# A change to a kernel

A Trainium2 kernel in Tile. Each change is traced through the code before it is run; then its result is given, and at the end why.

## The inputs

From the reference program:

~~~python
D_MODEL = 1024
BATCH = 1
SEQ = 256
DEPTH = 2
GRID_W = 64
CTX_LEN = 256
EPS = 1e-6
N_MOD = 9
D_FF = 2816
CONV_A_W = 256
CONV_A_K = 3
SGU_W = 256
SGU_GROUPS = 4
SGU_GROUP_W = SGU_W // SGU_GROUPS
CHUNK = 128
DA_HEADS = 4
DA_HEAD_DIM = 64
DA_W = DA_HEADS * 2 * DA_HEAD_DIM
ROPE_BASE = 10000.0
ROPE_NF = DA_HEAD_DIM // 4
Q_BLOCK = 128
CONF_W = 256
CONF_K = 31
N_BRANCH = 4
A_OFF = 0
B_OFF = A_OFF + 3 * CONV_A_W
Q_OFF = B_OFF + 2 * SGU_W
K_OFF = Q_OFF + DA_W
V_OFF = K_OFF + DA_W
D_OFF = V_OFF + DA_W
G_OFF = D_OFF + 2 * CONF_W
IN_COLS = G_OFF + N_BRANCH * D_MODEL
kernel_name = "hybrid_gated_mixers_dit_block"
_drawn_inputs = setup_inputs
def setup_inputs(seed: int = 0) -> dict:
    key = jax.random.key(seed)
    ks = iter(jax.random.split(key, 32))
    def nrm(shape, scale):
        return scale * jax.random.normal(next(ks), shape, jnp.float32)
    L, D = DEPTH, D_MODEL
    return {
        "x": nrm((BATCH, SEQ, D), 1.0),
        "c": nrm((BATCH, D), 1.0),
        "ctx": nrm((BATCH, CTX_LEN, D), 1.0),
        "c_ctx": nrm((D,), 1.0),
        "w_ada": nrm((L, D, N_MOD * D), 0.5 * D ** -0.5),
        "b_ada": nrm((L, N_MOD * D), 0.02),
        "norm_g": 1.0 + nrm((L, 3, D), 0.02),
        "ffn1_w1": nrm((L, D, D_FF), D ** -0.5),
        "ffn1_w3": nrm((L, D, D_FF), D ** -0.5),
        "ffn1_w2": nrm((L, D_FF, D), D_FF ** -0.5),
        "ffn2_w1": nrm((L, D, D_FF), D ** -0.5),
        "ffn2_w3": nrm((L, D, D_FF), D ** -0.5),
        "ffn2_w2": nrm((L, D_FF, D), D_FF ** -0.5),
        "w_in": nrm((L, D, IN_COLS), D ** -0.5),
        "conv_a_w": nrm((L, CONV_A_K, CONV_A_W), CONV_A_K ** -0.5),
        "w_a_out": nrm((L, CONV_A_W, D), CONV_A_W ** -0.5),
        "sgu_w": nrm((L, SGU_GROUPS, CHUNK, CHUNK), CHUNK ** -0.5),
        "sgu_b": nrm((L, SGU_GROUPS, CHUNK), 0.02),
        "w_b_out": nrm((L, SGU_W, D), SGU_W ** -0.5),
        "lam_p": nrm((L, 4, DA_HEAD_DIM), 0.1),
        "subln_g": 1.0 + nrm((L, 2 * DA_HEAD_DIM), 0.02),
        "w_c_out": nrm((L, DA_W, D), DA_W ** -0.5),
        "conf_dw": nrm((L, CONF_K, CONF_W), CONF_K ** -0.5),
        "conf_db": nrm((L, CONF_W), 0.02),
        "conf_ln_g": 1.0 + nrm((L, CONF_W), 0.02),
        "conf_ln_b": nrm((L, CONF_W), 0.02),
        "w_d_out": nrm((L, CONF_W, D), CONF_W ** -0.5),
        "w_o": nrm((L, D, D), D ** -0.5),
        "final_g": 1.0 + nrm((D,), 0.02),
    }
def setup_inputs(seed=0):
    import zlib
    import numpy as np
    out = dict(_drawn_inputs(seed))
    spreads = {}
    factors = {'norm_g': 4.042,
     'sgu_b': 41.232,
     'lam_p': 8.0,
     'subln_g': 64.0,
     'conf_db': 55.934,
     'conf_ln_g': 64.0,
     'conf_ln_b': 64.0,
     'final_g': 7.633}
    for name, (base, spread) in spreads.items():
        noise = np.random.default_rng([zlib.crc32(name.encode()), seed]).standard_normal(out[name].shape)
        drawn = base * np.exp(spread * noise) if base else spread * noise
        out[name] = jnp.asarray(drawn.astype(out[name].dtype))
    for name, factor in factors.items():
        out[name] = (out[name] * factor).astype(out[name].dtype)
    return out
~~~

## The kernel

This version passes the check below. Parts that the changes do not touch are left out, as marked.

~~~python
import itertools
from contextlib import ExitStack
import numpy as np
import concourse.bass as bass
import concourse.tile as tile
from concourse import mybir
from concourse._compat import with_exitstack
from concourse.masks import make_identity
F32 = mybir.dt.float32
F32R = mybir.dt.float32r
BF16 = mybir.dt.bfloat16
I32 = mybir.dt.int32
AF = mybir.ActivationFunctionType
ALU = mybir.AluOpType
PSUM = bass.MemoryType.PSUM
P = 128
D = 1024
KD = D // P
SEQ = 256
T = 2 * SEQ
DEPTH = 2
D_FF = 2816
KF = D_FF // P
CW = 256
CONF_K = 31
PAD = CONF_K // 2
HEADS = 4
EPS = 1e-6
NRAW, NW, NA = 6, 3, 36
NMM, NT2 = 3, 5
AHEAD, KEEP_LATE, ADA_LATE = 33, 200, 100
BACK, FRONT = 4, 3
JOIN = 2
HK = 3
DLAG = 2
LAG = 2
WARM = 20
LOADS = 3
ADA_FROM = 3
CONV = {1: 10, 2: 12}
SUBS = ((0, 8), (8, 16), (16, 22))
GC = float(np.sqrt(2.0 / np.pi))
LAM_INIT = [0.8 - 0.6 * float(np.exp(-0.3 * l)) for l in range(DEPTH)]
X_ = slice(0, SEQ)
C_ = slice(SEQ, T)
ALL = slice(0, T)
def f32(ap):
    return ap.bitcast(F32)
@with_exitstack
def backbone(ctx: ExitStack, tc: tile.TileContext, a: dict, out: bass.AP):
    nc = tc.nc
    pin = [False]
    class Engine:
        def __init__(self, e):
            self.e = e
        def __getattr__(self, name):
            f = getattr(self.e, name)
            if not pin[0]:
                return f
            def g(*x, **y):
                return tc.keep_in_program_order(f(*x, **y))
            return g
    V, S, G, PE, SP = (Engine(e) for e in (nc.vector, nc.scalar, nc.gpsimd, nc.tensor, nc.sync))
    cst = ctx.enter_context(tc.tile_pool(name="cst", bufs=1))
    act = ctx.enter_context(tc.tile_pool(name="act", bufs=1))
    wts = ctx.enter_context(tc.tile_pool(name="wts", bufs=1))
    tmp = ctx.enter_context(tc.tile_pool(name="tmp", bufs=1))
    sml = ctx.enter_context(tc.tile_pool(name="sml", bufs=1))
    psm = ctx.enter_context(tc.tile_pool(name="psm", bufs=NMM, space=PSUM))
    psx = ctx.enter_context(tc.tile_pool(name="psx", bufs=7 - NMM, space=PSUM))
    pst = ctx.enter_context(tc.tile_pool(name="pst", bufs=1, space=PSUM))
    n_ = [0]
    def nm(s):
        n_[0] += 1
        return f"{s}_{n_[0]}"
    def T2(dt=F32, tag="t2", bufs=NT2):
        return tmp.tile([P, T] if dt is not BF16 else [P, 2, T], dt, tag=tag, bufs=bufs, name=nm(tag))
    def A2(dt=F32R):
        return act.tile([P, T], dt, tag="a2", bufs=NA, name=nm("a2"))
    def HL(n):
        if 2 * n > T:
            return A2(), A2()
        t = A2()
        return t[:, :n], t[:, n:2 * n]
    def small(shape, dt=F32, tag="s", bufs=4):
        return sml.tile(shape, dt, tag=tag, bufs=bufs, name=nm(tag))
    def pmm():
        return psm.tile([P, T], F32, tag="mm", name=nm("mm"))
    def pax():
        return psx.tile([P, T], F32, tag="ax", name=nm("ax"))
    def pstat():
        return pst.tile([P, T], F32, tag="st", name=nm("st"))
    mhalf = cst.tile([P, 4], F32, name="mhalf")
    G.memset(mhalf, -0.5)
    s32 = cst.tile([P, KD, 32], F32, name="s32")
    G.memset(s32, 0.0)
    ident = cst.tile([P, P], F32, name="ident")
    make_identity(nc, ident)
    ones = cst.tile([P, 1], F32, name="ones")
    G.memset(ones, 1.0)
    cs = cst.tile([P, KD, 2], F32, name="cs")
    SP.dma_start(cs, a["cs"])
    XS = [act.tile([P, KD, SEQ], F32, tag=f"X{s}", bufs=1, name=f"X{s}") for s in range(2)]
    for s in range(2):
        for k in range(0, KD, KD // 2):
            SP.dma_start(XS[s][:, k:k + KD // 2, :], a["xT"][s][:, k:k + KD // 2, :])
    def X(m, c):
        return XS[c.start // SEQ][:, m, :]
    late = []
    def cload(name, shape, now=False):
        t = cst.tile(shape, F32, name=f"c_{name}")
        if now:
            G.dma_start(t, a[name])
        else:
            late.append((t, a[name]))
        return t
    b_ada = cload("b_ada", [P, DEPTH, 72, 2], True)
    norm_g = cload("norm_g", [P, DEPTH, 3, KD, 2], True)
    final_g = cload("final_g", [P, KD])
    rope = cload("rope", [P, 2, SEQ])
    conv_a = cload("conv_a", [P, DEPTH, 2, 3])
    conf_dw = cload("conf_dw", [P, DEPTH, 2, CONF_K])
    conf_v = cload("conf_v", [P, DEPTH, 3, 2])
    subln = cload("subln", [P, DEPTH])
    th = small([P, KD, 2], tag="sc")
    S.activation(th, cs, AF.Tanh, scale=0.5)
    V.tensor_scalar(th, th, 0.5, 0.5, ALU.mult, ALU.add)
    V.tensor_tensor(s32[:, :, 0:2], th, cs, ALU.mult)
    s_b = cst.tile([P, 2, D], F32, name="s_b")
    def late_loads():
        SP.dma_start(s_b, a["cs_b"])
        for t, src in late + list(zip(sgu_b, (a["sgu_b"][l] for l in range(DEPTH)))):
            SP.dma_start(t, src)
    def silu_b():
        for s in range(2):
            for o in range(0, D, T):
                th = T2()
                S.activation(th, s_b[:, s, o:o + T], AF.Tanh, scale=0.5)
                V.tensor_scalar(th, th, 0.5, 0.5, ALU.mult, ALU.add)
                V.tensor_tensor(s_b[:, s, o:o + T], th, s_b[:, s, o:o + T], ALU.mult)
    sgu_b = [cst.tile([P, 2, P], F32, name=f"sgub{l}") for l in range(DEPTH)]
    nlam = cst.tile([P, DEPTH], F32, name="nlam")
    sg = cst.tile([P, DEPTH], F32, name="sg")
    def constants():
        pin[0] = True
        lam_p = T2().rearrange("p (l i d) -> p l i d", l=DEPTH, i=4)
        G.dma_start(lam_p, a["lam_p"])
        lt = T2()[:, :DEPTH * 128].rearrange("p (l i d) -> p l i d", l=DEPTH, i=2)
        V.tensor_tensor(lt, lam_p[:, :, 0::2, :], lam_p[:, :, 1::2, :], ALU.mult)
        ls = small([P, DEPTH, 2], tag="ls", bufs=1)
        V.tensor_reduce(ls, lt, mybir.AxisListType.X, ALU.add)
        S.activation(ls, ls, AF.Exp)
        V.tensor_tensor(nlam, ls[:, :, 1], ls[:, :, 0], ALU.subtract)
        for l in range(DEPTH):
            V.tensor_scalar(nlam[:, l:l + 1], nlam[:, l:l + 1], -LAM_INIT[l], None, ALU.add)
            V.tensor_scalar(sg[:, l:l + 1], subln[:, l:l + 1], 1 - LAM_INIT[l], None, ALU.mult)
        pin[0] = False
    mods = [cst.tile([P, 72, 2], F32, name=f"mod{l}") for l in range(DEPTH)]
    nrm_a = [[cst.tile([P, KD, 2], F32, name=f"na{l}{i}") for i in range(3)] for l in range(DEPTH)]
    nrm_b = lambda l, i: mods[l][:, 3 * i * KD:(3 * i + 1) * KD, :]
    gate = [[cst.tile([P, KD, 2], F32, name=f"gt{l}{i}") for i in range(3)] for l in range(DEPTH)]
    def raw_load(src, n, ahead=AHEAD):
        r = wts.tile([P, 1024], F32, tag="raw", bufs=NRAW, name=nm("raw"))
        with tc.high_priority(offset=ahead):
            SP.dma_start(r[:, :n], src)
        return r
    class Weights(list):
        wide = 1024
    def split_to(hi, lo, r, o, n, prio=AHEAD, eng=None):
        with tc.high_priority(offset=prio):
            S.copy(hi[:, :n], r[:, o:o + n])
            step = T if eng is None else SEQ
            for q in range(0, n, step):
                e = min(n, q + step)
                (eng or V).tensor_tensor(lo[:, q:e], r[:, o + q:o + e], f32(hi[:, q:e]), ALU.subtract)
        return hi, lo
    def split(r, o, n, eng=None, prio=AHEAD):
        hi = wts.tile([P, 1024], F32R, tag="whi", bufs=NW, name=nm("whi"))
        lo = wts.tile([P, 1024], F32R, tag="wlo", bufs=NW, name=nm("wlo"))
        return Weights([split_to(hi, lo, r, o, n, prio, eng)])
    kept = {}
    def half_tiles(r, prio):
        w = Weights(split_to(A2(), A2(), r, x, T, prio) for x in range(0, 1024, T))
        w.wide = T
        return w
    def keep(key, src, n=2048):
        for o in range(0, n, 1024):
            r = raw_load(src[:, o:o + 1024], 1024)
            kept.setdefault(key, []).append(half_tiles(r, -KEEP_LATE))
    def pair(key, src, pinned=False):
        if key in kept:
            return kept[key]
        rs = [raw_load(src[:, o:o + 1024], 1024) for o in (0, 1024)]
        pin[0] = pinned
        ws = [split(r, 0, 1024) for r in rs]
        pin[0] = False
        return ws
    def mm3(ps, lhs, rhs, start, stop):
        (lh, ll), (rh, rl) = lhs, rhs
        PE.matmul(ps, lh, rh, start=start, stop=False)
        PE.matmul(ps, lh, rl, start=False, stop=False)
        PE.matmul(ps, ll, rh, start=False, stop=stop)
    def wk(w, k, n=P):
        i, o = divmod(k * n, w.wide)
        return tuple(x[:, o:o + n] for x in w[i])
    def cols(t, c):
        return t[0][:, c], t[1][:, c]
    def mods_ready(l, j, k):
        i, what = divmod(j, 3)
        v = mods[l][:, j * KD + k.start:j * KD + k.stop, :]
        if what == 1:
            V.scalar_tensor_tensor(nrm_a[l][i][:, k, :], v, 1.0, norm_g[:, l, i, k, :], ALU.add, ALU.mult)
        elif what == 2:
            V.tensor_scalar(gate[l][i][:, k, :], v, 1.0 if i == 1 else 0.25, None, ALU.mult)
    def ada_steps(l, js):
        for j in js:
            for k in range(KD):
                m = j * KD + k
                r = raw_load(a["w_ada"][l, m // 2][:, m % 2 * D:(m % 2 + 1) * D], D)
                with tc.high_priority(offset=-ADA_LATE):
                    for s in range(2):
                        junk = T2(BF16)
                        V.tensor_tensor_reduce(out=junk.rearrange("p a b -> p (a b)"),
                                               in0=r, in1=s_b[:, s, :], scale=1.0,
                                               scalar=0.0, op0=ALU.mult, op1=ALU.add,
                                               accum_out=mods[l][:, m, s:s + 1])
                yield
            v = mods[l][:, j * KD:(j + 1) * KD, :]
            V.tensor_tensor(v, v, b_ada[:, l, j * KD:(j + 1) * KD, :], ALU.add)
            mods_ready(l, j, slice(0, KD))
    def first_load(k):
        r = [A2(F32) for _ in range(4)]
        for x in range(4):
            SP.dma_start(r[x], a["w_ada0"][k][:, x * T:(x + 1) * T])
        return r, raw_load(a["ffn_a0"][k], 768, 0)
    def ada_first(k, r):
        ps = pax()
# ... lines 238 to 252 left out
        mods_ready(0, 1, slice(k, k + 1))
    def rsqrt(v, n):
        y = small([P, n], tag=f"ry{n}")
        G.tensor_tensor(y, v, mhalf[:, :n], ALU.pow)
        return y
    def bcast(ps, col):
        PE.matmul(ps, col.to_broadcast([P, P]), ident, start=True, stop=True)
    sq_acc = {}
    def square_in(m, c):
        key = c.start
        if key not in sq_acc:
            sq_acc[key] = tmp.tile([P, SEQ], F32, tag="ssq", bufs=2, name=nm("ssq"))
            S.activation(sq_acc[key], X(m, c), AF.Square)
            return
        sq = T2()
# ... lines 268 to 272 left out
    rms_out = []
    def rms(c, acc=None):
        if acc is None:
            acc = sq_acc.pop(c.start)
        nt = (c.stop - c.start) // P
        ps = pstat()
        for t in range(nt):
            PE.matmul(ps[:, t:t + 1], acc[:, t * P:(t + 1) * P], ones, start=True, stop=True)
        v = small([P, nt], tag="ms")
        V.tensor_scalar(v, ps[:, :nt], 1.0 / D, EPS, ALU.mult, ALU.add)
        y = rsqrt(v, nt)
        yield
        pb = pax()
        for t in range(nt):
            bcast(pb[:, t * P:(t + 1) * P], y[:, t:t + 1])
        rms_out.append(pb[:, :nt * P])
    def modulate(l, i, c, h, rb, k):
        s = c.start // SEQ
        t = T2()
        V.scalar_tensor_tensor(t[:, c], X(k, c), nrm_a[l][i][:, k, s:s + 1], rb, ALU.mult, ALU.mult)
        yield
        b = nrm_b(l, i)[:, k, s:s + 1]
        S.activation(h[k][0][:, c], t[:, c], AF.Identity, bias=b)
        V.scalar_tensor_tensor(h[k][1][:, c], t[:, c], b, f32(h[k][0][:, c]), ALU.add, ALU.subtract)
    def modulated(l, i, c, h):
        yield from rms(c)
        rb = rms_out.pop()
        for k in range(KD):
            for _ in modulate(l, i, c, h, rb, k):
                pass
            if k % HK == HK - 1:
                yield
    def h_tiles():
        return [tuple(act.tile([P, T], F32R, tag=f"h{x}", bufs=KD, name=nm("h" + x)) for x in "hl")
                for k in range(KD)]
    def residual(m, ps, l, i, c):
        for s in range(c.start // SEQ, c.stop // SEQ):
            xs = slice(s * SEQ, (s + 1) * SEQ)
            V.scalar_tensor_tensor(X(m, xs), ps[:, s * SEQ - c.start:(s + 1) * SEQ - c.start],
                                   gate[l][i][:, m, s:s + 1], X(m, xs), ALU.mult, ALU.add)
    def together(ws, h, cc):
        m = cc.stop - cc.start
        qs = [pmm() for _ in ws]
        for k in range(len(h)):
            for q, w in zip(qs, ws):
                mm3(q[:, :m], wk(w, k), cols(h[k], cc), k == 0, k == len(h) - 1)
        return qs
    def halves(c):
        return [slice(o, o + SEQ) for o in range(c.start, c.stop, SEQ)]
    pend = []
    def later(g):
        pend.append(g)
        return g
    def tick():
        for g in list(pend):
            try:
                next(g)
            except StopIteration:
                pend.remove(g)
    def settle(g):
        while g in pend:
            try:
                next(g)
            except StopIteration:
                pend.remove(g)
    def order(ms, c, front=0, back=0):
        if c.stop - c.start == SEQ:
            return [(m, c, True) for m in ms]
        x, y = halves(c)
        f, b = ms[:front], ms[len(ms) - back:]
        def apart(one):
            return [(m, x, True) for m in one] + [(m, y, m != one[-1]) for m in one[::-1]]
        return apart(f) + [(m, c, True) for m in ms[front:len(ms) - back]] + apart(b)
    class Norms:
        def __init__(self, l, i):
            self.l, self.i, self.h, self.g = l, i, None, {}
            self.left = {0: KD, SEQ: KD}
        def add(self, m, c):
            for hh in halves(c):
                square_in(m, hh)
                self.left[hh.start] -= 1
                if not self.left[hh.start]:
                    self.g[hh.start] = later(self.make(hh))
        def make(self, hh):
            self.h = self.h or h_tiles()
            return modulated(self.l, self.i, hh, self.h)
        def need(self, c):
            for hh in halves(c):
                if hh.start in self.g:
                    settle(self.g[hh.start])
            return self.h
    class Final(Norms):
        def __init__(self):
            self.h, self.g, self.left = None, {}, {0: KD}
            self.xg = [A2(F32).rearrange("p (k t) -> p k t", k=2) for _ in range(KD // 2)]
        def make(self, c):
            yield from rms(c)
            rb = rms_out.pop()
            for o in range(0, KD, 2):
                t = T2().rearrange("p (k t) -> p k t", k=2)
                V.tensor_tensor(t, self.xg[o // 2], rb.unsqueeze(1).to_broadcast([P, 2, SEQ]), ALU.mult)
                (SP if o % 4 else S).dma_start(out[:, o:o + 2, :], t)
        def add(self, m, c):
            super().add(m, c)
            S.mul(self.xg[m // 2][:, m % 2, :], X(m, c), final_g[:, m:m + 1])
    def swiglu(ps, g, cc):
        m = cc.stop - cc.start
        t = T2()
        S.activation(t[:, :m], ps[0][:, :m], AF.Tanh, scale=0.5)
        u = T2()
        V.scalar_tensor_tensor(u[:, :m], t[:, :m], 1.0, ps[0][:, :m], ALU.add, ALU.mult)
        V.tensor_tensor(u[:, :m], u[:, :m], ps[1][:, :m], ALU.mult)
        S.copy(g[0][:, cc], u[:, :m])
        V.tensor_tensor(g[1][:, cc], u[:, :m], f32(g[0][:, cc]), ALU.subtract)
    def ffn(l, f, src, c, nxt, ada=(), first=None, ahead=()):
        i = 2 * f
        pre = {}
        ada = iter(ada)
        for lo_j, hi_j in SUBS:
            g = {}
            js = list(range(lo_j, hi_j))
            if lo_j == 0 and first is not None:
                g = first()
                js = js[len(g):]
            g.update({j: HL(c.stop - c.start) for j in js})
            for j, cc, fresh in order(js, c, front=FRONT if lo_j == 0 and first is None else 0):
                h = src.need(cc)
                if c == X_ and lo_j == j == 0:
                    pre[2] = pair(None, a["ffn_a"][l, f, 2], True)
                if fresh:
                    w = pre.pop(j) if j in pre else pair(("ffn", j), a["ffn_a"][l, f, j])
                m = cc.stop - cc.start
                if lo_j == 0 and j < 2:
                    ps = together(w, h, cc)
                else:
                    ps = []
                    for y in range(2):
                        ps += together(w[y:y + 1], h, cc)
                        if first is not None or j >= ADA_FROM or lo_j:
                            next(ada, None)
                swiglu(ps, g[j], cc)
                if kept and cc.stop == c.stop and j == (0 if c == ALL else 1):
                    kept.clear()
                tick()
                if hi_j == KF and j >= hi_j - len(ahead):
                    ahead[j - hi_j]()
            nk = hi_j - lo_j
            last = hi_j == KF
            ws = {}
            qs = {}
            for n, (m, cc, fresh) in enumerate(order(list(range(KD)), c, back=BACK if last else 0)):
                for x in (range(JOIN) if n == 0 else (m,) if n >= JOIN and fresh else ()):
                    r = raw_load(a["ffn_b"][l, f, x][:, lo_j * P:hi_j * P], nk * P)
                    ws[x] = split(r, 0, nk * P)
                if n == 0:
                    qs = dict(enumerate(together([ws[x] for x in range(JOIN)], [g[lo_j + k] for k in range(nk)], cc)))
                q = qs.pop(m) if m in qs else together([ws[m]], [g[lo_j + k] for k in range(nk)], cc)[0]
                residual(m, q, l, i, cc)
                if last:
                    nxt.add(m, cc)
                else:
                    next(ada, None)
                tick()
        for _ in ada:
            pass
    def to_hl(src, n=T):
        hi, lo = HL(n)
        S.copy(hi[:, :n], src)
        V.tensor_tensor(lo[:, :n], src, f32(hi[:, :n]), ALU.subtract)
        return hi, lo
    def mix(l, nrm, c, nxt, ahead=()):
        n = c.stop - c.start
        ns = n // SEQ
        nt = n // P
        halves_c = halves(c)
        h = nrm.need(X_)
        W = SEQ + 2 * PAD
        def v3(x):
            return x[:, :n].rearrange("p (s t) -> p s t", t=SEQ)
        def feat(w, cc=c):
            return together([w], nrm.need(cc), cc)[0]
        def half(src, i):
            r = raw_load(src[:, 1024 * i:1024 * (i + 1)], 1024)
            return split(r, 0, 1024)
        cos, sin = rope[:, 0, :], rope[:, 1, :]
        swap = list(range(16, 32)) + list(range(16))
        def rotary(f, ps):
            S.copy(f, ps)
            rot = T2()
            V.stream_shuffle(rot[:, X_], f, swap)
            V.tensor_tensor(rot[:, X_], rot[:, X_], sin, ALU.mult)
            G.tensor_tensor(f, f, cos, ALU.mult)
            V.tensor_tensor(f, rot[:, X_], f, ALU.add)
        class Head:
            def __init__(self, hd):
                self.hd = hd
                self.q = HL(n)
                self.k = (A2(), A2())
                self.of = A2(F32)
            def put(self, dst, ps, cc):
                if cc.start == 0:
                    f = T2()
                    rotary(f[:, X_], ps[:, X_])
                    self.parts(dst, f[:, X_], X_)
                if cc.stop == T:
                    self.parts(dst, ps[:, C_.start - cc.start:C_.stop - cc.start], C_)
            def parts(self, dst, f, cc):
                S.copy(dst[0][:, cc], f)
                V.tensor_tensor(dst[1][:, cc], f, f32(dst[0][:, cc]), ALU.subtract)
            def put_q(self, ps, cc):
                self.put(self.q, ps, cc)
            def put_k(self, ps, cc):
                self.put(self.k, ps, cc)
        heads = {}
        def qk_fill(hd):
            src = a["w_qk"][l, hd]
            w = pair(None, src)
            heads[hd] = H = Head(hd)
            H.put_q(feat(w[0]), c)
            yield
            H.put_k(feat(w[1], ALL), ALL)
            yield
# ... lines 495 to 525 left out
        on = [None] * HEADS
# ... lines 527 to 589 left out
        def gelu2(dst, ps, m):
            s1 = T2()
            S.activation(s1[:, :m], ps, AF.Square)
            V.scalar_tensor_tensor(s1[:, :m], s1[:, :m], 1 / 0.044715, ps, ALU.add, ALU.mult)
            S.activation(s1[:, :m], s1[:, :m], AF.Tanh, scale=0.044715 * GC)
            V.scalar_tensor_tensor(dst, s1[:, :m], 1.0, ps, ALU.add, ALU.mult)
        def ln_stats(z, mv, t2):
            for t in range(2):
                st = small([P, 6], tag="bn")
                V.bn_stats(st, z[:, t * 256:(t + 1) * 256])
                V.bn_aggr(mv[:, 2 * t2 + t, :], st)
        def ln_apply(zs, mv, eps):
            vr = small([P, nt], tag="ms")
            V.tensor_scalar(vr, mv[:, :, 1], eps, None, ALU.add)
            rs = rsqrt(vr, nt)
            for t in range(nt):
                zz = zs[t // 2][:, (t % 2) * 256:(t % 2 + 1) * 256]
                V.tensor_scalar(zz, zz, mv[:, t, 0:1], rs[:, t:t + 1], ALU.subtract, ALU.mult)
        vn, u2, yb = [], [], []
# ... lines 609 to 629 left out
        def u_fill():
            w = pair(None, a["w_bu"][l])
            for ct in range(2):
                q = feat(w[ct])
                u2.append(A2(F32))
                gelu2(u2[ct][:, :n], q[:, :n], n)
                yield
        def spatial():
            ws = ws_[0]
            sb = sgu_b[l]
            for ct in range(2):
                sf = T2()
                for t2 in range(nt // 2):
                    ps = pax()
                    for t in range(2):
                        mm3(ps[:, t * 256:(t + 1) * 256],
                            cols(vn[t2], slice(t * 256 + ct * P, t * 256 + (ct + 1) * P)),
                            wk(ws, ct, 256), True, True)
                    for g in range(2):
                        rows = slice(64 * g, 64 * g + 64)
                        src = ps[rows].rearrange("p (t x) -> p t x", t=2)[:, :, g * P:(g + 1) * P]
                        dst = sf[rows, t2 * 256:(t2 + 1) * 256].rearrange("p (t x) -> p t x", t=2)
                        V.tensor_tensor(dst, src, sb[rows, ct:ct + 1, :].to_broadcast([64, 2, P]), ALU.add)
                V.scalar_tensor_tensor(sf[:, :n], sf[:, :n], 0.5, u2[ct][:, :n], ALU.mult, ALU.mult)
                yb.append(to_hl(sf[:, :n], n))
                yield
# ... lines 656 to 661 left out
        accs, yd = [], []
        def padded():
            pd = tmp.tile([P, 2, W], F32, tag="pad", bufs=2, name=nm("pad"))
            G.memset(pd, 0.0)
            return pd
        def d_fill():
            for ct in range(2):
                w = pair(None, a["w_d"][l, ct])
                pa = feat(w[0])
                yield
                pb = feat(w[1])
                t = T2()
                S.activation(t[:, :n], pb[:, :n], AF.Tanh, scale=0.5)
                pd = padded()
                V.scalar_tensor_tensor(pd[:, :ns, PAD:PAD + SEQ], v3(t), 1.0, v3(pa), ALU.add, ALU.mult)
                accs.append(A2(F32))
                taps.append(taps_of(pd, v3(accs[ct]), ct))
                yield
        taps, done = [], []
        def taps_of(pd, acc, ct):
            for j in range(CONF_K):
                src = pd[:, :ns, j:j + SEQ]
                if j == 0:
                    V.tensor_scalar(acc, src, dwh[:, ct, 0:1], conf_v[:, l, 0, ct:ct + 1], ALU.mult, ALU.add)
                else:
                    V.scalar_tensor_tensor(acc, src, dwh[:, ct, j:j + 1], acc, ALU.mult, ALU.add)
                yield
        def convolve(m):
            for _ in range(m):
                while taps and next(taps[0], taps) is taps:
                    taps.pop(0)
        def conf_norm():
            mv = small([P, nt, 2], tag="mv", bufs=2)
            zts = []
            for t2 in range(nt // 2):
                pt = pax()
                for t in range(2):
                    for ct in range(2):
                        tt = 2 * t2 + t
                        PE.transpose(pt[:, t * 256 + ct * P:t * 256 + (ct + 1) * P],
                                     accs[ct][:, tt * P:(tt + 1) * P], ident)
                z = A2(F32)
                S.copy(z, pt)
                ln_stats(z, mv, t2)
                zts.append(z)
            ln_apply(zts, mv, EPS)
            yield
            for ct in range(2):
                pt = pax()
                for tt in range(nt):
                    PE.transpose(pt[:, tt * P:(tt + 1) * P],
                                 zts[tt // 2][:, (tt % 2) * 256 + ct * P:(tt % 2) * 256 + (ct + 1) * P], ident)
                t = T2()
                S.activation(t[:, :n], pt[:, :n], AF.Tanh, bias=gb[:, 1, ct:ct + 1], scale=gb[:, 0, ct:ct + 1])
                y = T2()
                S.activation(y[:, :n], pt[:, :n], AF.Identity, bias=gb[:, 1, ct:ct + 1], scale=gb[:, 0, ct:ct + 1])
                V.scalar_tensor_tensor(y[:, :n], t[:, :n], 1.0, y[:, :n], ALU.add, ALU.mult)
                yd.append(to_hl(y[:, :n], n))
                yield
        ya = []
        def a_fill():
            for ct in range(2):
                w = pair(None, a["w_a"][l, ct])
                pc = feat(w[0])
                cg = T2()
                S.copy(cg[:, :n], pc[:, :n])
                yield
                px = feat(w[1])
                pd = padded()
                V.tensor_tensor(pd[:, :ns, 1:1 + SEQ], v3(cg), v3(px), ALU.mult)
                acc = A2(F32)
                av = v3(acc)
                V.tensor_scalar(av, pd[:, :ns, 0:SEQ], conv_a[:, l, ct, 0:1], None, ALU.mult)
                for j in (1, 2):
                    V.scalar_tensor_tensor(av, pd[:, :ns, j:j + SEQ], conv_a[:, l, ct, j:j + 1], av,
                                           ALU.mult, ALU.add)
                yield
                pg = feat(half(a["w_a"][l, 2], ct))
                V.tensor_tensor(acc[:, :n], acc[:, :n], pg[:, :n], ALU.mult)
                ya.append(to_hl(acc[:, :n], n))
                yield
        begin()
        others = itertools.chain(v_fill(), u_fill(), a_fill())
        per = 1 if ns == 2 else 2
        for hd in range(HEADS):
            H = heads[hd]
            fill = qk_fill(hd + 1) if hd < HEADS - 1 else iter(())
            for s in range(ns):
                at = [(A2(), A2()) for _ in range(2 if s == 0 else 1)]
                es = small([P, 2], tag="es", bufs=6)
                for qt in range(2):
                    later(unit(H, s, qt, at, es))
                    tick()
                    for _ in range(per):
                        if next(fill, fill) is fill:
                            next(others, None)
        for _ in others:
            tick()
        later(spatial())
        for _ in d_fill():
            tick()
        def gate_of(w):
            q = feat(w)
            t = A2(F32)
            S.activation(t[:, :n], q[:, :n], AF.Tanh, scale=0.5)
            tick()
            return t
        def gated(w, kk, ys, t, tot):
            q = pax()
            for k, y in enumerate(ys):
                mm3(q[:, :n], wk(w, kk + k), cols(y, slice(0, n)), k == 0, k == len(ys) - 1)
            V.scalar_tensor_tensor(t[:, :n], t[:, :n], 1.0, q[:, :n], ALU.add, ALU.mult)
            if tot is not None:
                V.tensor_tensor(t[:, :n], t[:, :n], tot[:, :n], ALU.add)
            return t
        tots = []
        for m in range(KD):
            w = pair(None, a["w_g"][l, m][:, 0:2048])
            ts = [gate_of(w[0]), gate_of(w[1])]
            convolve(CONV[ns])
            ts.append(gate_of(half(a["w_g"][l, m], 2)))
            if m == 0:
                while len(pend):
                    tick()
            w = half(a["w_out"][l, m], 0)
            tot = None
            for b, ys in enumerate((ya, yb, on)):
                tot = gated(w, 2 * b, ys, ts[b], tot)
            tots.append(tot)
            if not taps and not done:
                done.append(later(conf_norm()))
        convolve(2 * CONF_K)
        if not done:
            done.append(later(conf_norm()))
        merged = []
        ts = []
        ahead = list(ahead)
        dos = []
        for m in range(KD + DLAG):
            if ns == 1 and m in (1, 3):
                dos.append(half_tiles(raw_load(a["w_do"][l, len(dos)], 1024), AHEAD))
            if m < KD:
                ts.append(gate_of(half(a["w_g"][l, m], 3)))
            if m == DLAG - 1:
                settle(done[0])
            m -= DLAG
            if m < 0:
# ... lines 809 to 820 left out
        ws = {}
# ... lines 822 to 833 left out
    def pair_of(k, c):
        return XS[c.start // SEQ][:, k:k + 2, :].rearrange("p k t -> p (k t)")
    def root(st):
        v = small([P, 2], tag="ms")
        V.tensor_scalar(v, st[:, :2], 1.0 / D, EPS, ALU.mult, ALU.add)
        return rsqrt(v, 2)
    def first():
# ... lines 841 to 843 left out
        for _ in range(WARM):
            PE.matmul(warm[:, :P], ident, ident, start=True, stop=True)
        ys = []
# ... lines 847 to 866 left out
        for y, c in zip(ys, (X_, C_)):
            for t in range(2):
                bcast(pb[:, c.start + t * P:c.start + (t + 1) * P], y[:, t:t + 1])
        rb = [pb[:, c] for c in (X_, C_)]
        ps = [pmm() for _ in range(3)] + [pax() for _ in range(2)] + [pstat()]
        def ready(k):
            parts = [modulate(0, 0, c, n0.h, rb[c.start // SEQ], k) for c in (X_, C_)]
            for g in parts:
                next(g)
            w = split(loads[k][1], 0, 768, G)
            for g in parts:
                next(g, None)
            return w
        w = ready(0)
        for k in range(KD):
            if k + LOADS < KD:
                loads.append(first_load(k + LOADS))
            elif k + LOADS == KD:
                late_loads()
            steps = [lambda j=j: mm3(ps[j], wk(w, j), n0.h[k], k == 0, k == KD - 1) for j in range(6)]
            if k < KD - 1:
                ada = ada_first(k + 1, loads[k + 1][0])
                steps.insert(0, lambda: next(ada))
                steps.insert(2 if k else 3, lambda: next(ada, None))
            for f in steps:
                f()
            if k < KD - 1:
                w = ready(k + 1)
        pin[0] = False
        g = {j: (A2(), A2()) for j in range(3)}
        for j in range(3):
            swiglu(ps[2 * j:2 * j + 2], g[j], ALL)
        silu_b()
        constants()
        return g
    def for_ffn(l, f):
        return [lambda j=j: keep(("ffn", j), a["ffn_a"][l, f, j]) for j in range(2)]
    def for_mix(l):
        return [lambda: keep("qk", a["w_qk"][l, 0])] + [
            lambda b=b: keep(("v", b), a["w_v"][l][:, 2048 * b:2048 * (b + 1)]) for b in range(2)]
    n1, n2 = Norms(0, 1), Norms(0, 2)
    ffn(0, 0, n0, ALL, n1, ada_steps(0, range(2, 9)), first, for_mix(0))
    mix(0, n1, ALL, n2, for_ffn(0, 1))
    n3 = Norms(1, 0)
    ffn(0, 1, n2, ALL, n3, ada_steps(1, range(6)), None, for_ffn(1, 0))
    n4 = Norms(1, 1)
    ffn(1, 0, n3, ALL, n4, ada_steps(1, range(6, 9)), None, for_mix(1))
    n5 = Norms(1, 2)
    mix(1, n4, X_, n5, for_ffn(1, 1))
    fin = Final()
    ffn(1, 1, n5, X_, fin)
    fin.need(X_)
def _layout(i):
    f = lambda x: np.ascontiguousarray(x, dtype=np.float32)
    L = DEPTH
    g = {}
    cat = np.concatenate([i["x"][0], i["ctx"][0]], axis=0)
    g["xT"] = f(cat.T.reshape(KD, P, 2, SEQ).transpose(2, 1, 0, 3))
    g["cs"] = f(np.stack([i["c"][0], i["c_ctx"]], -1).reshape(KD, P, 2).transpose(1, 0, 2))
    def kp(w, n):
        *b, K, M = w.shape
        w = w.reshape(*b, K // P, P, M // n, n)
        nb = len(b)
        w = np.moveaxis(w, (nb + 2, nb + 1), (nb, nb + 1))
        return w.reshape(*b, M // n, P, K // P * n)
    g["cs_b"] = f(np.broadcast_to(np.stack([i["c"][0], i["c_ctx"]]), (P, 2, D)))
    wa = i["w_ada"].reshape(L, KD, P, 9216)
    g["w_ada0"] = f(wa[0, ..., :2048].reshape(KD, P, 2, KD, P).transpose(3, 1, 0, 2, 4).reshape(KD, P, 2048))
    g["w_ada"] = f(i["w_ada"].transpose(0, 2, 1).reshape(L, 36, 2, P, D).transpose(0, 1, 3, 2, 4).reshape(L, 36, P, 2 * D))
    twice = lambda x: np.repeat(x[..., None], 2, axis=-1)
    g["b_ada"] = f(twice(i["b_ada"].reshape(L, 72, P).transpose(2, 0, 1)))
    g["norm_g"] = f(twice(i["norm_g"].reshape(L, 3, KD, P).transpose(3, 0, 1, 2)))
    g["final_g"] = f(i["final_g"].reshape(KD, P).T)
    g["ffn_a"] = f(np.stack([np.concatenate([kp(i[f"ffn{k}_w1"], P), kp(i[f"ffn{k}_w3"], P)], -1)
                             for k in (1, 2)], 1))
    g["ffn_a0"] = f(np.stack([i["ffn1_w1"][0, :, :384].reshape(KD, P, 3, P),
                              i["ffn1_w3"][0, :, :384].reshape(KD, P, 3, P)], 3).reshape(KD, P, 768))
    g["ffn_b"] = f(np.stack([kp(i[f"ffn{k}_w2"], P) for k in (1, 2)], 1))
    w = i["w_in"]
    t = kp(w, P)
    two = lambda x, y: np.concatenate([t[:, x], t[:, y]], -1)
    g["w_a"] = f(np.stack([two(2, 4), two(3, 5), two(0, 1)], 1))
    g["w_bu"] = f(two(6, 7))
    g["w_bv"] = f(kp(w[..., 1024:1280], 256)[:, 0])
    g["w_qk"] = f(np.stack([two(10 + j, 14 + j) for j in range(HEADS)], 1))
    g["w_v"] = f(kp(w[..., 2304:2816], 512)[:, 0])
    g["w_d"] = f(np.stack([two(22, 24), two(23, 25)], 1))
    g["w_g"] = f(np.concatenate([t[:, 26 + 8 * b:34 + 8 * b] for b in range(4)], -1))
    g["w_out"] = f(np.concatenate([kp(i[n], P) for n in ("w_a_out", "w_b_out", "w_c_out")], -1))
    d = kp(i["w_d_out"], P)
    g["w_do"] = f(np.concatenate([d[:, x::4] for x in range(4)], -1))
    g["w_o"] = f(kp(i["w_o"], P))
    g["sgu_wT"] = f(i["sgu_w"].transpose(0, 3, 1, 2).reshape(L, P, 512))
    g["sgu_b"] = f(np.repeat(i["sgu_b"].reshape(L, 2, 2, 1, P), 64, axis=3).reshape(L, 2, P, P).transpose(0, 2, 1, 3))
    g["conv_a"] = f(i["conv_a_w"].reshape(L, 3, 2, P).transpose(3, 0, 2, 1))
    g["conf_dw"] = f(i["conf_dw"].reshape(L, CONF_K, 2, P).transpose(3, 0, 2, 1))
    g["conf_v"] = f(np.stack([i["conf_db"], i["conf_ln_g"], i["conf_ln_b"]], 1).reshape(L, 3, 2, P).transpose(3, 0, 1, 2))
    g["subln"] = f(i["subln_g"].T)
    g["lam_p"] = f(np.broadcast_to(i["lam_p"], (P, L, 4, 64)))
    tok = np.arange(SEQ)
    inv = (10000.0 ** (-np.arange(16, dtype=np.float32) / np.float32(16))).astype(np.float32)
    d = np.arange(P) % 64
    pos = np.where((d // 32 == 0)[:, None], (tok // 64)[None], (tok % 64)[None]).astype(np.float32)
    ang = (pos * inv[d % 16][:, None]).astype(np.float32)
    sign = np.where((d % 32) // 16 == 0, -1.0, 1.0).astype(np.float32)[:, None]
    g["rope"] = f(np.stack([np.cos(ang), np.sin(ang) * sign], 1))
    return g
def kernel(**inputs):
    import concourse.bacc as bacc
    from concourse.bass_utils import run_bass_kernel_spmd
    nc = bacc.Bacc("TRN2", target_bir_lowering=False, num_devices=1)
    arrays = _layout({k: np.asarray(v) for k, v in inputs.items()})
    aps = {k: nc.dram_tensor(f"in_{k}", v.shape, F32, kind="ExternalInput").ap() for k, v in arrays.items()}
    out = nc.dram_tensor("out_xT", (P, KD, SEQ), F32, kind="ExternalOutput").ap()
    with tile.TileContext(nc) as tc:
        backbone(tc, aps, out)
    r = run_bass_kernel_spmd(nc, [{f"in_{k}": v for k, v in arrays.items()}], core_ids=[0])
    o = r.results[0]["out_xT"].reshape(P, KD, SEQ)
    return np.ascontiguousarray(o.transpose(2, 1, 0)).reshape(1, SEQ, D)
~~~

## The check

Each version is built for the chip and then run in the instruction-level simulator with its race detector on. The run must end, and the outputs must be finite and agree with the reference within bounds. A version can fail by a data race, a semaphore race, a deadlock, NaN or inf, wrong values, a read of memory that it has not written, or a refusal by the build. The simulator fills memory that was never written with NaN and refuses most reads of bytes that still belong to an earlier tile. Tile gives a tile its slot at its first write; tiles of one tag take their slots in the order in which the code first writes them, while other ready work may be reordered; a deadlock over slots is found when the kernel is built.

## Change 1, to the kernel above

~~~diff
--- before.py
+++ after.py
@@ -116,7 +116,6 @@
         return t
     b_ada = cload("b_ada", [P, DEPTH, 72, 2], True)
     norm_g = cload("norm_g", [P, DEPTH, 3, KD, 2], True)
-    final_g = cload("final_g", [P, KD])
     rope = cload("rope", [P, 2, SEQ])
     conv_a = cload("conv_a", [P, DEPTH, 2, 3])
     conf_dw = cload("conf_dw", [P, DEPTH, 2, CONF_K])
@@ -361,20 +360,6 @@
                 if hh.start in self.g:
                     settle(self.g[hh.start])
             return self.h
-    class Final(Norms):
-        def __init__(self):
-            self.h, self.g, self.left = None, {}, {0: KD}
-            self.xg = [A2(F32).rearrange("p (k t) -> p k t", k=2) for _ in range(KD // 2)]
-        def make(self, c):
-            yield from rms(c)
-            rb = rms_out.pop()
-            for o in range(0, KD, 2):
-                t = T2().rearrange("p (k t) -> p k t", k=2)
-                V.tensor_tensor(t, self.xg[o // 2], rb.unsqueeze(1).to_broadcast([P, 2, SEQ]), ALU.mult)
-                (SP if o % 4 else S).dma_start(out[:, o:o + 2, :], t)
-        def add(self, m, c):
-            super().add(m, c)
-            S.mul(self.xg[m // 2][:, m % 2, :], X(m, c), final_g[:, m:m + 1])
     def swiglu(ps, g, cc):
         m = cc.stop - cc.start
         t = T2()
@@ -440,6 +425,119 @@
         S.copy(hi[:, :n], src)
         V.tensor_tensor(lo[:, :n], src, f32(hi[:, :n]), ALU.subtract)
         return hi, lo
+    halfs = (slice(0, T), slice(T, D))
+    def tok(t):
+        return slice(t * P, (t + 1) * P)
+    def part(x, o, n=P):
+        return tuple(y[:, o:o + n] for y in x)
+    def columns(src, i, n=2):
+        return split(raw_load(src[:, 1024 * i:1024 * i + n * T], n * T), 0, n * T)
+    def sweep(src, lhs, evac, nk=KD, held=4):
+        ps = [pmm(), pmm()]
+        n = nk // 2
+        def one(w, i, t):
+            for k in (2 * i, 2 * i + 1):
+                mm3(ps[t], lhs(k, t), wk(w, k % 2, T), k == 0, k == nk - 1)
+        for i in range(n - held):
+            w = columns(src, i)
+            for t in range(2):
+                one(w, i, t)
+        ws = [columns(src, i) for i in range(n - held, n)]
+        for t in range(2):
+            for i, w in zip(range(n - held, n), ws):
+                one(w, i, t)
+            evac(t, ps[t])
+            tick()
+    def spread(cols_):
+        o = [A2(F32), A2(F32)]
+        for hf in range(2):
+            q = pax()
+            for k in range(4):
+                bcast(q[:, k * P:(k + 1) * P], cols_[:, 4 * hf + k, 0:1])
+            S.copy(o[hf], q)
+        return o
+    class Rows:
+        def __init__(self):
+            self.x = XS[1].rearrange("p k t -> p (k t)").rearrange("p (t f) -> p t f", t=2)
+            self.ss = [[small([P, 1], tag="ss", bufs=8) for _ in range(2)] for _ in range(2)]
+        def turn(self):
+            for t in range(2):
+                for hf in range(2):
+                    q = pax()
+                    for k in range(4):
+                        PE.transpose(q[:, k * P:(k + 1) * P], XS[0][:, 4 * hf + k, tok(t)], ident)
+                    S.copy(self.x[:, t, halfs[hf]], q)
+                    yield
+        def add(self, t, hf, ps, g):
+            u = T2()
+            V.tensor_tensor(u, ps, g[hf], ALU.mult)
+            x = self.x[:, t, halfs[hf]]
+            V.tensor_tensor(x, x, u, ALU.add)
+            sq = T2()
+            S.activation(sq, x, AF.Square, accum_out=self.ss[t][hf])
+            if hf == 0:
+                V.tensor_scalar(self.ss[t][0], self.ss[t][0], D * EPS, None, ALU.add)
+        def root(self, t):
+            v = small([P, 1], tag="ms1")
+            V.tensor_scalar(v, self.ss[t][1], self.ss[t][0], 1.0 / D, ALU.add, ALU.mult)
+            return rsqrt(v, 1)
+    def renorm(rows, t, l, i, h):
+        y = rows.root(t)
+        xs = []
+        for hf in range(2):
+            xs.append(A2(F32))
+            V.tensor_scalar(xs[hf], rows.x[:, t, halfs[hf]], y, None, ALU.mult)
+        yield
+        for hf in range(2):
+            q = pax()
+            for k in range(4):
+                PE.transpose(q[:, k * P:(k + 1) * P], xs[hf][:, k * P:(k + 1) * P], ident)
+            u = T2()
+            hi, lo = h[t][hf]
+            for k in range(4):
+                c = slice(k * P, (k + 1) * P)
+                m, b = nrm_a[l][i][:, 4 * hf + k, 0:1], nrm_b(l, i)[:, 4 * hf + k, 0:1]
+                S.activation(hi[:, c], q[:, c], AF.Identity, bias=b, scale=m)
+                V.tensor_scalar(u[:, c], q[:, c], m, b, ALU.mult, ALU.add)
+            V.tensor_tensor(lo, u, f32(hi), ALU.subtract)
+    def ffn_rows(rows, h, g2, fg, fin):
+        g = []
+        def hidden(us):
+            q = pax()
+            for j in range(2):
+                for t in range(2):
+                    PE.transpose(q[:, j * SEQ + t * P:j * SEQ + (t + 1) * P], us[t][:, j * P:(j + 1) * P], ident)
+            g.append((A2(), A2()))
+            hi, lo = g[-1]
+            S.copy(hi, q)
+            V.tensor_tensor(lo, q, f32(hi), ALU.subtract)
+            yield
+        def late_hidden(us):
+            yield
+            yield from hidden(us)
+        def lhs(k, t):
+            return part(h[t][k // 4], k % 4 * P)
+        for j in range(KF // 2):
+            us = []
+            def evac(t, ps):
+                e = T2()
+                S.activation(e[:, :SEQ], ps[:, :SEQ], AF.Tanh, scale=0.5)
+                u = T2()
+                V.scalar_tensor_tensor(u[:, :SEQ], e[:, :SEQ], 1.0, ps[:, :SEQ], ALU.add, ALU.mult)
+                V.tensor_tensor(u[:, :SEQ], u[:, :SEQ], ps[:, SEQ:], ALU.mult)
+                us.append(u)
+                if t:
+                    later(late_hidden(us))
+            sweep(a["ffn_r"][j], lhs, evac)
+        while pend:
+            tick()
+        def ghs(k, t):
+            return part(g[k // 2], k % 2 * SEQ + t * P)
+        for hf in range(2):
+            def evac(t, ps, hf=hf):
+                rows.add(t, hf, ps, g2)
+                fin(t, hf)
+            sweep(a["ffn_s"][hf], ghs, evac, KF)
     def mix(l, nrm, c, nxt, ahead=()):
         n = c.stop - c.start
         ns = n // SEQ
@@ -760,6 +858,74 @@
         later(spatial())
         for _ in d_fill():
             tick()
+        def rows_end(rows, g1, h2):
+            def lhs(k, t):
+                return cols(h[k], tok(t))
+            def outs(w, ys, t, gt, tot):
+                q = pax()
+                for k, y in enumerate(ys):
+                    mm3(q, cols(y, tok(t)), wk(w, k, T), k == 0, k == len(ys) - 1)
+                V.scalar_tensor_tensor(gt, gt, 1.0, q, ALU.add, ALU.mult)
+                if tot is not None:
+                    V.tensor_tensor(gt, gt, tot, ALU.add)
+                return gt
+            def gates(b, hf):
+                gt = [A2(F32), A2(F32)]
+                sweep(a["w_gr"][2 * b + hf], lhs,
+                      lambda t, ps: S.activation(gt[t], ps, AF.Tanh, scale=0.5))
+                return gt
+            turn = rows.turn()
+            tots = []
+            for hf in range(2):
+                tot = [None, None]
+                for b in range(3):
+                    gt = gates(b, hf)
+                    convolve(CONV[1])
+                    if hf == b == 0:
+                        while len(pend):
+                            tick()
+                    ys = (ya, yb, on)[b]
+                    src = a["w_outr"][hf, b]
+                    w = Weights(columns(src, i)[0] for i in range(len(ys) // 2))
+                    tot = [outs(w, ys, t, gt[t], tot[t]) for t in range(2)]
+                    next(turn, None)
+                tots.append(tot)
+            convolve(2 * CONF_K)
+            done = later(conf_norm())
+            g3 = [gates(3, hf) for hf in range(2)]
+            settle(done)
+            merged = {}
+            def merge(hf):
+                for m in range(4 * hf, 4 * hf + 4, 2):
+                    q = pax()
+                    for x in range(2):
+                        for t in range(2):
+                            PE.transpose(q[:, x * SEQ + t * P:x * SEQ + (t + 1) * P],
+                                         tots[hf][t][:, (m % 4 + x) * P:(m % 4 + x + 1) * P], ident)
+                    hi, lo = A2(), A2()
+                    S.activation(hi, q, AF.Copy, scale=0.5)
+                    V.scalar_tensor_tensor(lo, q, 0.5, f32(hi), ALU.mult, ALU.subtract)
+                    for x in range(2):
+                        merged[m + x] = part((hi, lo), x * SEQ, SEQ)
+            for hf in range(2):
+                w = columns(a["w_dor"][hf], 0)
+                for t in range(2):
+                    tots[hf][t] = outs(w, yd, t, g3[hf][t], tots[hf][t])
+            for hf in range(2):
+                merge(hf)
+            def mhs(k, t):
+                return part(merged[k], t * P)
+            def evac(hf):
+                def f(t, ps):
+                    rows.add(t, hf, ps, g1)
+                    if hf:
+                        later(renorm(rows, t, 1, 2, h2))
+                return f
+            sweep(a["w_or"][0], mhs, evac(0), held=0)
+            sweep(a["w_or"][1], mhs, evac(1))
+        if ns == 1:
+            rows_end(*nxt)
+            return
         def gate_of(w):
             q = feat(w)
             t = A2(F32)
@@ -911,11 +1077,27 @@
     ffn(0, 1, n2, ALL, n3, ada_steps(1, range(6)), None, for_ffn(1, 0))
     n4 = Norms(1, 1)
     ffn(1, 0, n3, ALL, n4, ada_steps(1, range(6, 9)), None, for_mix(1))
-    n5 = Norms(1, 2)
-    mix(1, n4, X_, n5, for_ffn(1, 1))
-    fin = Final()
-    ffn(1, 1, n5, X_, fin)
-    fin.need(X_)
+    rows = Rows()
+    h2 = [[(A2(), A2()) for _ in range(2)] for _ in range(2)]
+    g1 = spread(gate[1][1])
+    mix(1, n4, X_, (rows, g1, h2))
+    g2 = spread(gate[1][2])
+    fg = [A2(F32), A2(F32)]
+    for hf in range(2):
+        SP.dma_start(fg[hf], a["final_r"][:, halfs[hf]])
+    xg = [A2(F32), A2(F32)]
+    def fin(t, hf):
+        x = rows.x[:, t, halfs[hf]]
+        if hf == 0:
+            G.tensor_tensor(xg[t], x, fg[0], ALU.mult)
+            return
+        y = rows.root(t)
+        o = [A2(F32), A2(F32)]
+        V.scalar_tensor_tensor(o[1], x, y, fg[1], ALU.mult, ALU.mult)
+        SP.dma_start(out[t][:, halfs[1]], o[1])
+        S.mul(o[0], xg[t], y)
+        S.dma_start(out[t][:, halfs[0]], o[0])
+    ffn_rows(rows, h2, g2, fg, fin)
 def _layout(i):
     f = lambda x: np.ascontiguousarray(x, dtype=np.float32)
     L = DEPTH
@@ -936,7 +1118,7 @@
     twice = lambda x: np.repeat(x[..., None], 2, axis=-1)
     g["b_ada"] = f(twice(i["b_ada"].reshape(L, 72, P).transpose(2, 0, 1)))
     g["norm_g"] = f(twice(i["norm_g"].reshape(L, 3, KD, P).transpose(3, 0, 1, 2)))
-    g["final_g"] = f(i["final_g"].reshape(KD, P).T)
+    g["final_r"] = f(np.broadcast_to(i["final_g"], (P, D)))
     g["ffn_a"] = f(np.stack([np.concatenate([kp(i[f"ffn{k}_w1"], P), kp(i[f"ffn{k}_w3"], P)], -1)
                              for k in (1, 2)], 1))
     g["ffn_a0"] = f(np.stack([i["ffn1_w1"][0, :, :384].reshape(KD, P, 3, P),
@@ -956,6 +1138,14 @@
     d = kp(i["w_d_out"], P)
     g["w_do"] = f(np.concatenate([d[:, x::4] for x in range(4)], -1))
     g["w_o"] = f(kp(i["w_o"], P))
+    g["w_gr"] = f(kp(w[1, :, 3328:], T))
+    g["w_outr"] = f(np.stack([np.pad(kp(i[n][1], T), ((0, 0), (0, 0), (0, 2048 - i[n].shape[1] * 4)))
+                              for n in ("w_a_out", "w_b_out", "w_c_out")], 1))
+    g["w_dor"] = f(kp(i["w_d_out"][1], T))
+    g["w_or"] = f(kp(i["w_o"][1], T))
+    g["ffn_r"] = f(np.concatenate([kp(i[f"ffn2_{n}"][1], SEQ).reshape(KF // 2, P, KD, SEQ) for n in ("w1", "w3")], -1)
+                   .reshape(KF // 2, P, KD * T))
+    g["ffn_s"] = f(kp(i["ffn2_w2"][1], T))
     g["sgu_wT"] = f(i["sgu_w"].transpose(0, 3, 1, 2).reshape(L, P, 512))
     g["sgu_b"] = f(np.repeat(i["sgu_b"].reshape(L, 2, 2, 1, P), 64, axis=3).reshape(L, 2, P, P).transpose(0, 2, 1, 3))
     g["conv_a"] = f(i["conv_a_w"].reshape(L, 3, 2, P).transpose(3, 0, 2, 1))
@@ -977,9 +1167,8 @@
     nc = bacc.Bacc("TRN2", target_bir_lowering=False, num_devices=1)
     arrays = _layout({k: np.asarray(v) for k, v in inputs.items()})
     aps = {k: nc.dram_tensor(f"in_{k}", v.shape, F32, kind="ExternalInput").ap() for k, v in arrays.items()}
-    out = nc.dram_tensor("out_xT", (P, KD, SEQ), F32, kind="ExternalOutput").ap()
+    out = nc.dram_tensor("out_x", (2, P, D), F32, kind="ExternalOutput").ap()
     with tile.TileContext(nc) as tc:
         backbone(tc, aps, out)
     r = run_bass_kernel_spmd(nc, [{f"in_{k}": v for k, v in arrays.items()}], core_ids=[0])
-    o = r.results[0]["out_xT"].reshape(P, KD, SEQ)
-    return np.ascontiguousarray(o.transpose(2, 1, 0)).reshape(1, SEQ, D)
+    return np.ascontiguousarray(r.results[0]["out_x"]).reshape(1, SEQ, D)
~~~

### Trace

**1. The hunks.**
- `final_g` and class `Final` go. Their loads, `xg` tiles and output DMAs go with them.
- New helpers are `columns` (tags `raw`, `whi`, `wlo`), `sweep` (two `mm` banks), `spread` (`ax`, two `a2`), `Rows` (a view of `XS[1]`, tag `ss`) and `renorm` (`a2`, `ax`, `t2`, writes `h2`). `ffn_rows` is also new.
- In `mix`, `rows_end` handles `ns == 1` with token rows on partitions.
- The tail builds `rows`, `h2`, `g1`, `g2`, `fg` and `fin`.
- `_layout` gains `final_r`, `w_gr`, `w_outr`, `w_dor`, `w_or`, `ffn_r` and `ffn_s`. The output becomes `(2, P, D)`.

**2. Do the new weight layouts match `columns` and `wk`?** `kp(w[1, :, 3328:], T)` starts at G_OFF = 768+512+3*512+512 = 3328 and gives (8, P, 4096). `columns(src, i)` takes 1024 columns, which are k-tiles 2i and 2i+1 of 512 each, and `wk(w, k % 2, T)` picks offset 0 or 512. `w_outr` pads 2*512 = 1024 by 2048-256*4 = 1024 for the two narrow branches and by 0 for `w_c_out`, so it becomes (2, 3, P, 2048). `w_dor` is (2, P, 1024) and `w_or` is (2, P, 4096). `ffn_r` holds 256 columns of w1 and 256 of w3 per k, matching `ps[:, :SEQ]` and `ps[:, SEQ:]`. `ffn_s` is 22*512 wide, and `nk=KF` gives n = 11. All indices fit.

**3. Does `Rows.x` overwrite context rows still needed?** `turn` writes `XS[1]` in `rows_end`, after the norm of C_ has been emitted. Tile tracks that write after those reads. Four pieces are produced, and the six `next(turn, None)` calls cover all four before `rows.add`. `self.x[:, t, halfs[hf]]` is therefore written before it is read.

**4. Is the root right?** `ss[t][0]` gets D*EPS added, and `root` computes (ss1 + ss0)/D, which is the mean square plus EPS. Gate factors carry over: 0.25 with the doubled silu, and 1.0 with the 0.5 in `merge`. `spread` gives out[m, n] = col[n], with four finished single matmuls in disjoint columns of one bank. The arithmetic closes.

**5. PSUM and `a2` room.** `mm` 3 + `ax` 4 + `st` 1 = 8 banks. A sweep uses two `mm` tiles in separate banks, so neither `start=True` clears the other's bits, in keeping with the Trainium skill's page on PSUM. After the heads, `a2` holds g1 2, `on`/`ya`/`yb` 8, `tots` 4, a new pair 2 and `accs` 2, or 18 of 36. During the head phase `begin`, `unit` and `v_fill` are partly left out, so that total cannot be formed. `h2` takes slots only at its first writes in `renorm`.

**6. How many split weights does a sweep keep?** `ws = [columns(src, i) for i in range(n - held, n)]` with n = 4 and held = 4 makes four `whi`/`wlo` pairs, w0 to w3. NW is 3. In code order, t = 0 reads w0..w3 into `ps[0]`, then `evac(0)`, then `tick()`, then t = 1 reads w0..w3 into `ps[1]`. Then w3's first write needs the slot of w0, and w0 is released only after its t = 1 matmuls.

Is that alone a deadlock? Take `gates(0, 0)`. The t = 1 matmuls on w0 need `h`, which is ready, and `ps[1]`, a free bank. They are ready work and may be moved ahead of the t = 0 matmuls on w3. w0 is then freed and w3 is written. The same holds for `w_or[1]`, whose t = 1 operands are in `merged`, written before the sweep. The later `ffn_s` sweeps read `g` after `while pend: tick()`. These sweeps survive, provided that t = 1 depends on nothing behind `evac(0)`.

**7. Which sweep has a t = 1 operand made behind `evac(0)`?** Follow `pend` across the end of `mix`. In `sweep(a["w_or"][1], mhs, evac(1))`:
- t = 0: `later(renorm(rows, 0, ...))`, and `tick()` runs its first stage (`root`, `xs`).
- t = 1: `later(renorm(rows, 1, ...))`, and `tick()` finishes renorm 0, writing `h2[0]`. It runs only the first stage of renorm 1.

`mix` returns with renorm 1 stopped at its `yield`. `spread`, the `fg` loads and the definition of `fin` do not tick.

`ffn_rows` begins its j = 0 sweep. Its t = 0 part reads `h[0]`, which is written. `evac(0)` and then `tick()` emit the second stage of renorm 1, so `h2[1]` is written in code before the t = 1 matmuls. No unwritten read arises. The slots are another matter.

**8. The j = 0 sweep of `ffn_r`, by slots.**
- `ps[0]` completes only after its matmuls on w3.
- w3 (`whi`, `bufs=3`) waits for w0 to be released.
- w0's last readers are the t = 1 matmuls with k = 0, 1: `mm3(ps[1], lhs(k, 1), ...)`, reading `h[1][0]` hi and lo.
- `h[1][0]` lo is written by `V.tensor_tensor(lo, u, f32(hi), ALU.subtract)` in renorm 1, which needs its own `u = T2()` written first.
- That `u` has tag `t2`. Earlier in code, `evac(0)` first writes its `e = T2()` with `S.activation(e[:, :SEQ], ps[:, :SEQ], AF.Tanh, ...)`, and then its own `u`, from `ps[0]`. Tiles of one tag are first written in the order of the code, so renorm's `u` cannot be written before `e`.
- `e` reads `ps[0]`, the first item.

The ring is `ps[0]` → w3 → w0's release → t = 1 matmul → `h[1]` → renorm's `u` → `e` → `ps[0]`.

**9. Can anything break the ring?** Five `t2` slots do not help, because the block is the order of first writes and not the count. Reordering on PE does not help either, since the t = 1 matmul lacks its data. Three `whi` slots hold w0, w1 and w2, and each waits for the same t = 1 pass over `h[1]`. `high_priority` on the splits cannot create a slot. In step 6's sweeps the t = 1 operands predate `evac(0)`, so only this one closes.

**10. Remaining places.** In `fin`, hf = 0 writes `xg[t]` before hf = 1 reads it, and the GpSimd operands are all SBUF. Both output halves of each `t` are stored. `late_hidden` yields once and is drained before `ghs`. No other fault is seen.

**11. Weighing.** Layouts, arithmetic and the `XS[1]` reuse hold. The ring in step 8 depends on no timing and is met when slots are assigned, before simulation. The forecast is a deadlock found by the build.

Verdict before the run: it deadlocks (chance of passing: 8 in 100).

### Result

The version deadlocked.

~~~text
DeadlockException: Deadlock detected!
Tile whi_3221_16505 (needed by I-16507, InstTensorCopy from kernel.py::170) is waiting for a slot of tag 'whi' of pool 'wts' (bufs=3); all of that tag's slots are held by whi_3212_16484, whi_3215_16491, whi_3218_16498.
Tile raw_3257_16704 (needed by I-16705, InstDMACopy from kernel.py::164) is waiting for a slot of tag 'raw' of pool 'wts' (bufs=6); all of that tag's slots are held by raw_3220_16503, raw_3233_16600, raw_3236_16607, raw_3239_16614, raw_3242_16621, raw_3254_16697.
If the tiles on a line above must be live at the same time, raise bufs= for their tag or give some of them another tag.
  line 1171, in kernel: with tile.TileContext(nc) as tc:
~~~

## Trying a fix

Step 8 found this ring. Name counters place whi_3221 as w3 of the j = 0 `ffn_r` sweep, with whi_3212, whi_3215 and whi_3218 as w0 to w2; raw_3257 queues behind unread raw_3220. A repair must emit renorm 1's second stage before that sweep's `e`.

~~~diff
--- before.py
+++ after.py
@@ -518,4 +518,6 @@
         def lhs(k, t):
             return part(h[t][k // 4], k % 4 * P)
+        while pend:
+            tick()
         for j in range(KF // 2):
             us = []
~~~

With `pend` drained first, `h[1]` and renorm's `u` precede every `e`, so the t = 1 matmuls on w0 can free its slot while w3 waits. Later sweeps have both operands written beforehand. By the end of `ffn_r`, `g` 22, `h2` 8, `g2` 2 and `fg` 2 make 34 of 36 `a2` slots. That fits if earlier tiles are released. The chief risk is a hidden fault in the output stage, which the build never reached. Chance of passing: 85 in 100.

The patched version passed the check.

The pass bears out step 8's ring: draining `pend` before the loop frees w0 while `held=4` stays. It cures the fault for the check; the patched version was not run on a chip. In the written order it gives up renorm 1's second stage behind the t = 0 matmuls of j = 0. Draining at the end of `rows_end` would be another place. The word "must" before the patch is too strong: by the code, a tag of its own for renorm's `u` would also cut the link from `e` to `u`, though that was not run. The `a2` total rested on unprinted releases and was not measured.

## Why change 1 failed

The stated rule of the check decides the case: tiles of one tag are first written in the order of the code, so a scratch tile can make an operand wait for work whose result it does not use. Before the change, `src.need(cc)` settled a half's norm ahead of the matmuls that read it, and a `pair` of splits fitted the three `whi` slots.

On a chip. The build stops while the instructions are being ordered, so no program exists and nothing reaches a chip.

The trace in hindsight. Steps 7 to 9 decided it: the unfinished `renorm` for t = 1, then the ring through `t2` at j = 0. The runs settle step 6's doubt: the other four-pair sweeps, `gates`, `w_or[1]` and `ffn_s`, cleared with `held=4` and three slots in the patched version. Step 5 left the head-phase `a2` total open because of left-out lines, and the verdict did not rest on it.

To carry over. When a loop holds more weight tiles than its tag has slots and counts on a second pass to free the first, check that no operand of that pass has to wait for the first pass's evacuation, whether through its data or through the first-write order of a shared scratch tag.
